# A change to a kernel

A Trainium2 kernel in raw Bass. Each change is traced through the code before it is run; then its result is given, and at the end why.

## The inputs

From the reference program:

~~~python
D_MODEL = 2048
BATCH = 1
SEQ = 256
DEPTH = 1
S5_WIDTH = D_MODEL // 2
S5_GROUP = 16
S5_GROUPS = S5_WIDTH // S5_GROUP
S5_STATE = 64
S5_DT_MIN = 0.001
S5_DT_MAX = 0.1
DN_HEADS = 8
DN_DK = 128
DN_DV = 128
DN_QK_WIDTH = DN_HEADS * DN_DK
DN_V_WIDTH = DN_HEADS * DN_DV
DN_CONV = 4
DN_CHUNK = 64
DN_DT_MIN = 0.001
DN_DT_MAX = 0.1
FFN_DIM = 5632
FFN_CONV = 3
NORM_EPS = 1e-6
OFF_U = S5_WIDTH
OFF_QKV = OFF_U + 2 * DN_QK_WIDTH + DN_V_WIDTH
OFF_Z = OFF_QKV + DN_V_WIDTH
OFF_BETA = OFF_Z + DN_HEADS
OFF_ALPHA = OFF_BETA + DN_HEADS
OFF_GS = OFF_ALPHA + D_MODEL
N_IN = OFF_GS + D_MODEL
SPLITS = [OFF_U, OFF_QKV, OFF_Z, OFF_BETA, OFF_ALPHA, OFF_GS]
GRID_W = 64
CTX_LEN = 256
D_MIX = D_MODEL
D_ATTN = D_MIX // 2
D_RWKV = D_MIX - D_ATTN
HEAD_DIM = 64
N_HEADS_A = D_ATTN // HEAD_DIM
N_KV_HEADS = 4
GQA_GROUP = N_HEADS_A // N_KV_HEADS
WINDOW = 128
BLOCK = 128
BAND = BLOCK + 2 * WINDOW
ROPE_BASE = 10000.0
RWKV_HEAD = 64
N_HEADS_R = D_RWKV // RWKV_HEAD
def setup_inputs(seed=0):
    out = dict(first_inputs(seed))
    for name, value in second_inputs(seed + 1).items():
        if name != "x":
            out[name + "_2"] = value
    return out
def setup_inputs(seed=0):
    import zlib
    import numpy as np
    out = dict(_drawn_inputs(seed))
    spreads = {}
    factors = {'mix_norm_w': 4.271,
     's5_log_dt': 38.352,
     's5_a_re': 64.0,
     's5_a_im': 38.128,
     's5_b_re': 52.584,
     's5_b_im': 54.912,
     's5_c_re': 53.32,
     's5_c_im': 53.736,
     'dn_norm_w': 8.0,
     'ffn_norm_w': 3.855,
     'final_norm_w': 2.742,
     'ada_b_2': 2.781,
     'norm1_g_2': 5.249,
     'norm2_g_2': 26.113,
     'attn_sink_2': 8.0,
     'w_up_2': 13.557,
     'k_k_2': 200.0,
     'k_a_2': 5.173,
     'lnx_g_2': 172.43,
     'lnx_b_2': 200.0,
     'w0_2': 3.664}
    for name, (base, spread) in spreads.items():
        noise = np.random.default_rng([zlib.crc32(name.encode()), seed]).standard_normal(out[name].shape)
        drawn = base * np.exp(spread * noise) if base else spread * noise
        out[name] = jnp.asarray(drawn.astype(out[name].dtype))
    for name, factor in factors.items():
        out[name] = (out[name] * factor).astype(out[name].dtype)
    return out
~~~

## The kernel

This version passes the check below. Parts that the changes do not touch are left out, as marked.

~~~python
import concourse.bass as bass
from concourse import mybir
from contextlib import ExitStack
import numpy as np
F32 = mybir.dt.float32
F32R = mybir.dt.float32r
U32 = mybir.dt.uint32
ALU = mybir.AluOpType
ACT = mybir.ActivationFunctionType
AX = mybir.AxisListType
ds = bass.ds
P = 128
T = 256
# ... lines 14 to 23 left out
PW = PIECE * P
LOOK = 3
# ... lines 26 to 30 left out
class Steps:
    def __init__(self, sem, names):
        self.sem, self.names, self.k = sem, names, 0
    def did(self, name):
        assert self.names[self.k % len(self.names)] == name, (self.names[self.k % len(self.names)], name)
        self.k += 1
        return self.sem
    def at(self, i, name):
        return self.sem, i * len(self.names) + (self.names.index(name) + 1)
    def before(self, i, bodies=1):
        return self.sem, i * (bodies * len(self.names))
PHASES = [("w_in", 18), ("glu", 4), ("dn_proj", 2), ("w_out", 4), ("ffn_up", 22), ("ffn_down", 12),
          ("w_in2", 10), ("w_out2", 4), ("ffn_up2", 22), ("ffn_down2", 12)]
ROUND0, _r = {}, 0
for _n, _c in PHASES:
    ROUND0[_n] = _r
# ... lines 47 to 50 left out
TURN0, _t = {}, 0
for _n, _c in PHASES:
    TURN0[_n] = _t
# ... lines 54 to 65 left out
def program(nc, d):
    ctx = ExitStack()
    with ctx:
        base = (nc.sbuf_base + 63) // 64 * 64
        def sb(name, shape, offset, dt=F32):
            return nc.alloc_sbuf_tensor_at(name, [P] + list(shape), dt, offset=base + int(offset * KB))
        def sem(name):
            return ctx.enter_context(nc.semaphore(name))
        def steps(name, names):
            return Steps(sem(name), names.split())
# ... lines 76 to 80 left out
        ident = sb("ident", [P], 83.5)
# ... lines 82 to 91 left out
        H0, A0, TMP = 87.75, 119.75, 191.75
# ... lines 93 to 95 left out
        def pcol(name, n=0, width=1):
            return par[:, COL[name] + n:COL[name] + n + width]
# ... lines 98 to 103 left out
        ada_row, ada_row_d, ada_row_t = sb("ada_row", [512], TMP + 6), sb("ada_row_d", [512], H0 + 17.25), sb("ada_row_t", [512], 60)
# ... lines 105 to 158 left out
        po = [ctx.enter_context(nc.psum_tensor(f"po{n}", [P, 512], F32)) for n in range(4)]
        pa = [ctx.enter_context(nc.psum_tensor(f"pa{n}", [P, 512], F32)) for n in range(4)]
# ... lines 161 to 164 left out
        hi_ready, lo_ready, used = sem("hi_ready"), sem("lo_ready"), sem("used")
        free = [sem(f"free{n}") for n in range(4)]
# ... lines 167 to 171 left out
        sv = steps("split_dve", "lo0 lo1 lo2 lo3")
# ... lines 173 to 176 left out
        def load_round(sp, src, rnd, n, first=False, chunks=range(4), ring=4):
# ... lines 178 to 182 left out
        def split_hi(act, rnd, k, width=PW, ring=4):
            if k >= 8:
                rnd, k = rnd + 1, k - 8
            if k % 2 == 0:
                act.wait_ge(landed[k // 2], rnd * 16 + 16)
            act.wait_ge(used, rnd * 8 + k - 3)
            act.activation(w_hi[:, k % 4, 0:width], raw[:, k // 2 % ring, (k % 2) * PW:(k % 2) * PW + width],
                           ACT.Copy).then_inc(hi_ready, 1)
        def split_lo(dve, rnd, k, width=PW, ring=4):
            if k >= 8:
                rnd, k = rnd + 1, k - 8
            dve.wait_ge(hi_ready, rnd * 8 + k + 1)
            dve.tensor_tensor(w_lo[:, k % 4, 0:width], raw[:, k // 2 % ring, (k % 2) * PW:(k % 2) * PW + width],
                              w_hi[:, k % 4, 0:width].bitcast(F32), ALU.subtract).then_inc(lo_ready, 1)
        def products(pe, rnd, k, tiles, bank, act_hi, act_lo, first, last, turn=None):
# ... lines 198 to 208 left out
        def project(pe, phase, rounds, act_hi, act_lo, k_tiles, r_off=0, t_off=0, split=None):
            per = 8 if k_tiles == 8 else 4
            with pe.Fori(0, rounds) as i:
                rnd = i + (ROUND0[phase] + r_off)
                for k in range(8):
                    o = k if k_tiles == 8 else k // 2
                    half = 0 if k_tiles == 8 else k % 2
                    turn = None
                    if split is not None and k < 2:
                        pe.wait_ge(*sv.at(split, ("lo1", "lo3")[k]))
                    if half == 0:
                        turn = i * (per // 4) + (TURN0[phase] + t_off + o // 4)
# ... lines 221 to 264 left out
        def split_dve(dve, m, out_lo, out_hi, shift=None):
# ... lines 266 to 275 left out
        def freed(phase, i, per, o, r_off=0):
            return free[o % 4], i * (per // 4) + (TURN0[phase] + r_off + o // 4 + 1)
# ... lines 278 to 280 left out
        def settle(eng):
            eng.sem_inc(settled, 1)
        def quarters(bank):
            return bank[:].rearrange("p (m s) -> p m s", m=4)
        def b4(n):
            return quarters(pa[n])
        ADA_S5, ADA_DN, ADA_ATT = 10, 6, 8
        ada_landed = [sem("ada_landed0"), sem("ada_landed1")]
        ada_used, ada_copied, ada_cols, ada_read = sem("ada_used"), sem("ada_copied"), sem("ada_cols"), sem("ada_read")
# ... lines 290 to 329 left out
        def ada_chunk(pe, m, bank):
            c = m % 4
            pe.wait_ge(ada_landed[m % 2], (m // 2 + 1) * 16)
            w = raw[:, 2 + m % 2, :]
            for t in range(4):
                mm = pe.matmul(bank[32 * t:32 * t + 2, :], cve[:, 4 * c + t, :], w[:, t * 512:t * 512 + 512],
                               start=c == 0, stop=c == 3)
            mm.then_inc(ada_used, 1)
        def ada_columns(pe, b, row, out):
            pe.wait_ge(ada_copied, b + 1)
            for s in range(4):
                mm = pe.matmul(out[:, 2 * s:2 * s + 2], row[:, s * P:s * P + P], ada_sel[:], start=True, stop=True)
            mm.then_inc(ada_cols, 1)
        def ada_act(act, b, row, bank):
            act.wait_ge(ada_used, b * 4 + 4)
            if b:
                act.wait_ge(ada_cols, b)
            act.activation(row[:], bank[:], ACT.Copy).then_inc(ada_copied, 1)
        def ada_dve(dve, b, out):
            dve.wait_ge(ada_cols, b + 1)
            m = out[:, 0:8].rearrange("p (n s) -> p n s", s=2)
            last = dve.tensor_tensor(mod[:, 4 * b:4 * b + 4], m[:, :, 0], pcol("ada_b", 4 * b, 4), ALU.add)
            if b < 8:
                last = dve.tensor_tensor(modc[:, 4 * b:4 * b + 4], m[:, :, 1], pcol("ada_b", 4 * b, 4), ALU.add)
            last.then_inc(ada_read, 1)
# ... lines 355 to 403 left out
            dve.tensor_tensor(w(1), lr, w(0), ALU.mult).then_inc(s5cv.did("p1"), 1)
# ... lines 405 to 409 left out
            dve.tensor_scalar(w(3), w(3), PI_IN, -PI_IN, ALU.min, ALU.max).then_inc(s5cv.did("p2"), 1)
# ... lines 411 to 506 left out
        def s5_dve(dve):
# ... lines 508 to 539 left out
            for n in range(S5_N):
# ... lines 541 to 546 left out
                cos = s_cos[:, b:b + 1, :].broadcast_to([P, 2, T])
                sin = s_sin[:, b, :, :]
# ... lines 549 to 553 left out
                dve.tensor_tensor(s_v[:], pq, cos, ALU.mult).then_inc(s5v.did("v0"), 1)
# ... lines 555 to 676 left out
            dve.tensor_reduce(n_s[S], ident[S, 0:8], AX.X, ALU.add).then_inc(unv.did("s0"), 1)
            dve.wait_ge(*unv.at(0, "s0"))
            dve.tensor_scalar(n_s[S], n_s[S], float(P) - 1.0, 1.0, ALU.mult, ALU.add).then_inc(unv.did("s1"), 1)
# ... lines 680 to 723 left out
        def rows_dve(dve, link):
            g0, g1 = d_g[H8, 0, :], d_g[H8, 1, :]
# ... lines 726 to 886 left out
        DN_TURNS = 27
# ... lines 888 to 898 left out
        def dn_act(act, i):
# ... lines 900 to 906 left out
            for a in range(2):
                for t in range(2):
                    m = a * 2 + t
                    last = act.activation(d_bv[:, m, :], pa[3][:, m * P:m * P + P], ACT.Copy,
                                          scale=d_cols[:, t, 1, 2 * i + a:2 * i + a + 1])
# ... lines 912 to 963 left out
            dve.tensor_tensor(d_kb[:], b2(2), k, ALU.mult).then_inc(dnv.did("kb"), 1)
# ... lines 965 to 981 left out
            dve.tensor_tensor(i_a[:], b4(0), i_a[:], ALU.mult).then_inc(dnv.did("at"), 1)
# ... lines 983 to 1068 left out
        def dn_glu_act(act):
            for i in range(4):
                dn = dn_act(act, i)
                for t in range(DN_TURNS):
# ... lines 1073 to 1075 left out
                    if t >= 6 and t % 6 == 0:
                        k = t // 3 - 1
                        act.wait_ge(used, glu_round(i) * 8 + k + 1)
                        if i or k > 1:
                            act.wait_ge(*glu_v.before(i * 4 + k // 2))
                        act.activation(gsg[:, 0, :], glu_bank(i * 8 + k), ACT.Sigmoid).then_inc(free[k % 4], 1)
# ... lines 1082 to 1084 left out
        def dn_glu_dve(dve):
            for i in range(4):
                dn = dn_dve(dve, i)
                for t in range(DN_TURNS):
# ... lines 1089 to 1091 left out
                    if t >= 7 and t % 6 == 1:
                        k = t // 6 * 2 - 1
                        n = i * 4 + k // 2
                        dve.wait_ge(*freed("glu", i, 8, k))
                        dve.tensor_tensor(gsg[:, 1, :], glu_bank(i * 8 + k - 1), gsg[:, 0, :], ALU.mult)\
                           .then_inc(free[(k - 1) % 4], 1)
                        dve.wait_ge(*freed("glu", i, 8, k - 1))
# ... lines 1099 to 1106 left out
        def dn_glu_pe(pe):
            glu = pieces(pe, "glu", 4, 0, ys_hi, ys_lo, 8, glu_bank, three_banks("glu", 0))
            for i in range(4):
                dn = dn_pe(pe, i)
                for t in range(DN_TURNS):
# ... lines 1112 to 1118 left out
                    if what == "chunk":
                        if b % 4 == 0:
                            pe.wait_ge(ada_read, b // 4)
                        ada_chunk(pe, b, po[3])
                    if what == "columns":
                        ada_columns(pe, b, ada_row_d, po[3])
        xc = sb("xc", [KD, T], A0 + 32)
        T2 = 2 * T
        zkv = sb("zkv", [16, T2], A0 + 32)
        zk, zv = zkv[:, 0:8, :], zkv[:, 8:16, :]
        zl = sb("zl", [2, T2], A0 + 64)
        kv = sb("kv", [4, T2], A0 + 68)
        zg = sb("zg", [2, T], A0 + 76)
# ... lines 1132 to 1147 stand in the diff
        k_s, k_a, k_kd = pair("k_s", [T], H0, 1), pair("k_a", [T], H0 + 2, 1), pair("k_kd", [T], H0 + 4, 1)
        k_cs, k_gi, k_gp = pair("k_cs", [T], H0 + 6, 1), pair("k_gi", [T], H0 + 8, 1), pair("k_gp", [T], H0 + 10, 1)
        k_nt = pair("k_nt", [4, C], H0 + 8, 1)
        k_x, k_bo = k_s[0], k_a[0]
        k_bh, k_kh = pair("k_bh", [T], H0 + 12, 1), pair("k_kh", [T], H0 + 14, 1)
        j_a = {x: pair(f"j_a_{x}", [4, C], H0 + 16 + 2 * n, 1) for n, x in enumerate("cl")}
        j_inv = {x: pair(f"j_inv_{x}", [4, C], H0 + 20 + 2 * n, 1) for n, x in enumerate("cl")}
        j_p, j_work = pair("j_p", [4, C], 76, 1), pair("j_work", [4, C], 78, 1)
        k_ah, k_g = pair("k_ah", [4, T], H0 + 24, 4), pair("k_g", [4, T], R2, 4)
# ... lines 1157 to 1169 left out
        k_kk = sb("k_kk", [T2], R4 + 7)
        k_u = [sb("k_u0", [P], R3 + 7.25), sb("k_u1", [P], R4 + 9)]
        k_S, k_ur = pair("k_S", [P], 84.5, 0.5), pair("k_ur", [P], 85.5, 0.5)
        o_hi = sb("o_hi", [KD, T], H0, F32R)
        o_lo = sb("o_lo", [KD, T], H0 + 16, F32R)
        def order(e):
            return range(NCH) if e == 0 else range(NCH - 1, -1, -1)
        xc_in = sem("xc_in")
        att_in, rwk_in = sem("att_in"), sem("rwk_in")
        k_up_in, k_gate_in = sem("k_up_in"), sem("k_gate_in")
# ... lines 1180 to 1188 stand in the diff
            out = []
            for s in range(NCH):
                for n in per_chunk(s, x == "l" and s == NCH - 1, x == "c" and s == 0):
# ... lines 1192 to 1195 left out
        pre_p = {x: steps(f"pre_p_{x}", "s0 s1 a0 a1 vt bk0 bk1 hd im0 im1 nt0 nt1 hv nv0 nv1 "
                          + lat(x, "bh ab0 ab1 kh ak0 ak1 ") + "sum " + lat(x, "bonus")) for x in "cl"}
        pre_a = {x: steps(f"pre_a_{x}", "s0 s1 a0 a1 vt gi0 gp0 g0 bk0 gi1 gp1 g1 bk1 nv0 nv1 sqrt") for x in "cl"}
# ... lines 1199 to 1212 left out
        X, I, inv_bank = (pa[2], po[2]), (pa[0], po[0], pa[1], po[1]), (pa[3], po[3])
# ... lines 1214 to 1219 left out
        def project2(pe):
            def piece(rnd, k, o, half, wide, turn):
                tiles = [(s, half * 8 + s) for s in range(8)]
                if not wide:
                    return products(pe, rnd, k, tiles, o % 4, h_hi, h_lo, half == 0, half == 1, turn)
                if turn is not None:
                    pe.wait_ge(free[o % 4], turn)
                pe.wait_ge(lo_ready, rnd * 8 + k + 1)
                for n, (s, t) in enumerate(tiles):
                    hi, lo = (w[:, k % 4, s * P:s * P + P] for w in (w_hi, w_lo))
                    for w, part in ((lo, 0), (hi, 1), (hi, 0)):
                        mm = pe.matmul(po[o % 4][:].rearrange("p (s t) -> p s t", s=2), w, hh[:, ::-1, part, t, :],
                                       start=half == 0 and n == 0 and w is lo,
                                       stop=half == 1 and n == 7 and w is hi and part == 0)
                return mm
            def part(rounds, r_off, wide):
                with pe.Fori(0, rounds) as i:
                    for k in range(8):
                        turn = i + (TURN0["w_in2"] + r_off) if k % 2 == 0 else None
# ... lines 1239 to 1245 stand in the diff
                a, b = (slice(None), slice(1, T)), (slice(None), slice(0, T - 1))
            else:
                a, b = (slice(1, T),), (slice(0, T - 1),)
            P0 = (slice(None),)
            dve.tensor_scalar(out, src, ts0[:, n], None, ALU.mult).then_inc(shift_sum, 1)
            dve.wait_ge(shift_sum, at + 1)
            dve.scalar_tensor_tensor(out[P0 + a], src[P0 + b], par[:, ds_of(COL["ts_prev"], n)], out[P0 + a],
                                     ALU.mult, ALU.add).then_inc(shift_sum, 1)
            dve.wait_ge(shift_sum, at + 2)
            dve.scalar_tensor_tensor(out[P0 + b], src[P0 + a], par[:, ds_of(COL["ts_next"], n)], out[P0 + b],
                                     ALU.mult, ALU.add).then_inc(inc, 1)
# ... lines 1257 to 1356 stand in the diff
                if k % 4 == 1 and f == 0:
                    act.wait_ge(*freed(phase, i, 4, k // 2))
                    act.activation(conv_a[:], conv_a[:], ACT.Silu).then_inc(ff_silu, 1)
                if k % 4 == 1 and f == 1:
                    act.wait_ge(used, rnd * 8 + k + 1)
                    act.wait_ge(ff_prod, j + KF)
                    act.activation(conv_a[:], po[k // 2][:, 0:T], ACT.Silu).then_inc(free[k // 2], 1)
                if k % 4 == 3:
                    act.wait_ge(ff_prod, j + (KF * f + 1))
                    settle(act)
                    act.activation(f_hi[:, ds(j, 1), :], conv_v[:], ACT.Copy).then_inc(ff_hi, 1)
            round_act(act, phase, 22, body)
        def ffn_up_dve(dve, phase, f, round_dve, conv):
            def body(i, rnd, k):
# ... lines 1371 to 1373 left out
                if k % 4 == 1 and f == 0:
                    dve.wait_ge(used, rnd * 8 + k + 1)
                    conv(dve, conv_a[:], o, w, 3, at).then_inc(free[o], 1)
                if k % 4 == 3:
                    dve.wait_ge(used, rnd * 8 + k + 1)
                    if f == 0:
                        conv(dve, conv_v[:], o, w, 3, at).then_inc(free[o], 1)
                        dve.wait_ge(*freed(phase, i, 4, o))
# ... lines 1382 to 1384 left out
                    else:
                        dve.wait_ge(*freed(phase, i, 4, o - 1))
                        dve.tensor_tensor(conv_v[:], po[o][:, 0:T], conv_a[:], ALU.mult).then_inc(free[o], 1)
                        dve.wait_ge(*freed(phase, i, 4, o))
                        dve.sem_inc(ff_prod, 1)
                    dve.wait_ge(ff_hi, j + (KF * f + 1))
                    dve.tensor_tensor(f_lo[:, ds(j, 1), :], conv_v[:], f_hi[:, ds(j, 1), :].bitcast(F32),
                                      ALU.subtract).then_inc(ff_lo, 1)
# ... lines 1393 to 1402 left out
        def ffn_down_dve(dve, phase, f, final=False):
            def body(i, final):
                for q in range(24):
                    rnd = i * 3 + (ROUND0[phase] + q // 8)
                    if q % 6 == 5:
                        o = q // 6
                        xt = x[:, ds(i * 4 + o, 1), :]
                        dve.wait_ge(used, rnd * 8 + q % 8 + 1)
                        if f:
                            dve.scalar_tensor_tensor(xt, po[o][:, 0:T], mod[:, ds(i * 4 + (80 + o), 1)], xt,
                                                     ALU.mult, ALU.add).then_inc(free[o], 1)
# ... lines 1414 to 1448 left out
            def tile(j, q, behind=True):
                woven(C=chunk(eng, j, "c", q), V=inverse(eng, j, "l"), P=prep(eng, j + 1, "c", 1 - q),
                      O=post(eng, j - 1, 1 - q) if behind else None)
                woven(C=chunk(eng, j, "l", q), V=inverse(eng, j + 1, "c"), P=prep(eng, j + 1, "l", 1 - q))
# ... lines 1453 to 1471 left out
        def prep_pe(pe, j, x, q):
            A, V, Q = pre_a[x], pre_v[x], pre_p[x]
# ... lines 1474 to 1510 left out
            def heads(swap, bank, w, m):
# ... lines 1512 to 1570 left out
        def prep_act(act, j, x, q):
            A, V, Q = pre_a[x], pre_v[x], pre_p[x]
            U = slot(x, q)
            B = slice(2 * U, 2 * U + 2)
            for n, (out, col) in enumerate(((k_s, "w0"), (k_a, "a0"))):
                for e in range(2):
                    act.wait_ge(*Q.at(j, f"a{e}"))
                    settle(act)
                    act.activation(out[e][:], I[e][:, n * T:n * T + T], ACT.Sigmoid,
                                   bias=par[:, ds(j + (COL[col] + 8 * e), 1)]).then_inc(A.did(f"{'sa'[n]}{e}"), 1)
# ... lines 1581 to 1602 left out
        def prep_dve(dve, j, x, q):
            A, V, Q = pre_a[x], pre_v[x], pre_p[x]
# ... lines 1605 to 1610 left out
            def scale(name, e=0):
                return par[:, ds(j + (COL[name] + 8 * e), 1)]
            def tile(v, h=H):
                return v[:, ds(j, 1), h].rearrange("p a t -> p (a t)")
# ... lines 1615 to 1701 left out
        def chunk_pe(pe, j, x, q):
            A, V, Q = ch_a[x], ch_v[x], ch_p[x]
# ... lines 1704 to 1823 left out
        def post_dve(dve, j, q):
# ... lines 1825 to 1827 left out
            def scale(name):
# ... lines 1829 to 1831 left out
            dve.tensor_tensor(k_y[:], X[1][:, T:T2], k_y[:], ALU.add).then_inc(po_v.did("y1"), 1)
# ... lines 1833 to 1845 left out
            then(dve.tensor_tensor(k_y[:], k_y[:], k_bv[:, q], ALU.add), "add")
# ... lines 1847 to 1850 left out
        def first_keys_dve(dve):
            dve.tensor_scalar(k_kk[:, 0:T], zk[:, 0, 0:T], pcol("k_k"), None, ALU.mult).then_inc(k0v.did("kq"), 1)
# ... lines 1853 to 1857 left out
            dve.reciprocal(k_nrm[:], k_nrm[:]).then_inc(k0v.did("rec"), 1)
# ... lines 1859 to 1867 left out
        def load_ada_att(sp):
            sp.wait_ge(hi_ready, ROUND0["w_out2"] * 8)
            sp.wait_ge(lo_ready, ROUND0["w_out2"] * 8)
            for m in range(4 * (ADA_S5 + ADA_DN), 96):
                ada_load(sp, m)
            sp.wait_ge(*po_v.before(8))
        def block2_sp(sp):
            load_phase(sp, "w_in2", "w_in2", 10)
            load_phase(sp, "w_out2", "w_out2", 4, between=load_ada_att)
            load_phase(sp, "ffn_up2", "ffn_up2", 22)
            load_down(sp, "ffn_down2", "ffn_down2")
            sp.wait_ge(*nv.at(6, "h"))
            sp.dma_start(d["out"], x[:]).then_inc(out_done, 16)
            sp.wait_ge(out_done, 16)
# ... lines 1882 to 1888 stand in the diff
            pool.wait_ge(*atp.before(8))
            for t, n in ((k_masks, "k_masks"), (k_bd, "k_bd"), (k_rst, "k_rst")):
                pool.dma_start(t[:], d[n]).then_inc(rwk_in, 16)
            rk_pool(pool)
        def block2_act(act, round_act):
# ... lines 1894 to 1896 left out
            act.wait_ge(*sv.at(2, "lo3"))
            act.wait_ge(xc_in, 16)
            norm_act(act, 4, xc)
            split_act(act, 3, hc_hi, 4, lambda t: modc[:, t:t + 1])
            def on_kv(i, rnd, k):
                if k % 2:
# ... lines 1903 to 1921 stand in the diff
            act.activation(zg[:, 0, :], zg[:, 0, :], ACT.Sigmoid).then_inc(low_a, 1)
            act.activation(zg[:, 1, :], zg[:, 1, :], ACT.Sigmoid).then_inc(low_a, 1)
            act.wait_ge(*k0v.at(0, "eps"))
            act.activation(k_nrm[:], k_nrm[:], ACT.Sqrt).then_inc(k0a.did("sqrt"), 1)
            rk_act(act)
            act.wait_ge(*po_v.before(8))
            for n, src in enumerate((q, zr)):
                for m in range(2):
                    s = slice(8 * n + 4 * m, 8 * n + 4 * m + 4)
                    act.activation(o_hi[:, s, :], src[:, 4 * m:4 * m + 4, :], ACT.Copy).then_inc(sa.did(f"hi{2 * n + m}"), 1)
# ... lines 1932 to 1939 left out
        def block2_dve(dve, round_dve, conv):
# ... lines 1941 to 1950 left out
            dve.wait_ge(*sv.at(3, "lo3"))
            link(dve.tensor_tensor(ts0[:], pcol("ts_prev", 0, 28), pcol("ts_next", 0, 28), ALU.add))
            link(dve.tensor_scalar(ts0[:], ts0[:], -1.0, 1.0, ALU.mult, ALU.add))
            def shift_round(dst, n0, base_n, at0, wide=True):
                def body(i, rnd, k):
                    if k % 2:
                        o = k // 2
                        dve.wait_ge(used, rnd * 8 + k + 1)
                        w = T2 if wide else T
                        out = dst[:, ds(i * 4 + (n0 + o), 1), :].rearrange("p a t -> p (a t)")
                        shifted(dve, out, po[o][:, 0:w], ds(i * 4 + (base_n + o), 1), wide,
                                i * 8 + (at0 + 2 * o), free[o])
                return body
            def low_round(i, rnd, k):
                if k % 2:
                    o = k // 2
                    dve.wait_ge(used, rnd * 8 + k + 1)
                    out = zl[:, o, :] if o < 2 else zg[:, o - 2, :]
                    n = 16 + o if o < 2 else 24 + o
                    shifted(dve, out, po[o][:, 0:T2 if o < 2 else T], slice(n, n + 1), o < 2, i * 8 + (32 + 2 * o), free[o])
            nothing = lambda i, rnd, k: None
            round_dve(dve, "w_in2", 2, shift_round(zk, 0, 0, 0))
# ... lines 1973 to 1988 stand in the diff
            for n, src in enumerate((q, zr)):
                for m in range(2):
                    s = slice(8 * n + 4 * m, 8 * n + 4 * m + 4)
                    dve.wait_ge(*sa.at(4, f"hi{2 * n + m}"))
                    dve.tensor_tensor(o_lo[:, s, :], src[:, 4 * m:4 * m + 4, :], o_hi[:, s, :].bitcast(F32), ALU.subtract)\
                       .then_inc(sv.did(f"lo{2 * n + m}"), 1)
            def on_out(i, rnd, k):
                if k % 2:
                    o = k // 2
                    xt = x[:, ds(i * 4 + o, 1), :]
                    dve.wait_ge(used, rnd * 8 + k + 1)
                    dve.scalar_tensor_tensor(xt, po[o][:, 0:T], mod[:, ds(i * 4 + (32 + o), 1)], xt,
                                             ALU.mult, ALU.add).then_inc(free[o], 1)
# ... lines 2002 to 2005 left out
            ffn_up_dve(dve, "ffn_up2", 1, round_dve, conv)
            ffn_down_dve(dve, "ffn_down2", 1, True)
            all_freed(dve, "end")
            norm_dve(dve, 6, lambda t: pcol("final2", t), x)
        def block2_pe(pe):
            norm_pe(pe, 3)
            pe.wait_ge(*sv.at(2, "lo3"))
# ... lines 2013 to 2027 stand in the diff
            pe.wait_ge(*k0v.at(0, "sq"))
            pe.matmul(pa[2][:, 0:T], k_bd[:], k_nrm[:], start=True, stop=True).then_inc(k0p.did("sum"), 1)
            pe.wait_ge(*k0v.at(0, "eps"))
            rk_pe(pe)
            project(pe, "w_out2", 4, o_hi, o_lo, 16, split=4)
# ... lines 2033 to 2042 left out
        def load_phase(sp, phase, name, rounds, first=False, between=None, after=None):
# ... lines 2044 to 2049 left out
            elif after is not None:
                load_round(sp, chunk_rows(name), ROUND0[phase], 0, chunks=(0, 1), ring=after)
                sp.wait_ge(ada_used, 4 * (ADA_S5 + ADA_DN))
# ... lines 2053 to 2055 left out
        def load_gates_and_ada(sp):
            w_in = chunk_rows("w_in")
            for n in range(S5_N + 2):
# ... lines 2059 to 2061 left out
                if n == 2:
                    sp.wait_ge(hi_ready, (ROUND0["w_in"] + 10) * 8)
                    sp.wait_ge(lo_ready, (ROUND0["w_in"] + 10) * 8)
# ... lines 2065 to 2067 left out
        def load_glu_and_ada(sp):
            first = 4 * ADA_S5
            at = {b: t for t, (what, b) in DN_ADA.items() if what == "chunk"}
            turn = {("glu", n): DN_TURNS * (n // 4) + 6 * (n % 4) - (19 if n % 4 < 2 else 16) for n in range(16)}
# ... lines 2072 to 2111 left out
        def _(act):
# ... lines 2113 to 2115 left out
            def round_act(act, phase, rounds, body, r_off=0):
                with act.Fori(0, rounds) as i:
                    for k in range(8):
                        split_hi(act, i + (ROUND0[phase] + r_off), k + LOOK)
                        body(i, i + (ROUND0[phase] + r_off), k)
# ... lines 2121 to 2182 left out
        def _(dve):
# ... lines 2184 to 2187 left out
            def round_dve(dve, phase, rounds, body, r_off=0):
                with dve.Fori(0, rounds) as i:
                    for k in range(8):
                        body(i, i + (ROUND0[phase] + r_off), k)
                        split_lo(dve, i + (ROUND0[phase] + r_off), k + LOOK)
            def nothing(i, rnd, k):
# ... lines 2194 to 2330 left out
def constants():
# ... lines 2332 to 2338 left out
    before = same & (t[:, None] < t[None, :])
# ... lines 2340 to 2403 left out
def block2_layout(a, out, parts):
# ... lines 2405 to 2411 left out
    heads = [h for j in range(8) for h in ((j, 4 + j) if j < 4 else (4 + j, 8 + j))]
    q_cols = np.concatenate([np.arange(64) + 64 * h for h in heads])
    r0 = 1536
    sel = lambda lo, n: w[:, lo:lo + n]
# ... lines 2416 to 2422 stand in the diff
    out["ffn_up2"] = tiles(np.concatenate([g["ffn_w1"][0], g["ffn_w3"][0]], 1))[inter]
    out["ffn_down2"] = tiles(g["ffn_w2"][0])
    rk_w = np.zeros((8, P, 4, P), f32)
# ... lines 2426 to 2471 left out
~~~

## The check

Each version is built for the chip and then run in the instruction-level simulator with its race detector on. The run must end, and the outputs must be finite and agree with the reference within bounds. A version can fail by a data race, a semaphore race, a deadlock, NaN or inf, wrong values, a read of memory that it has not written, or a refusal by the build. The simulator fills memory that was never written with NaN and refuses most reads of bytes that still belong to an earlier tile.

## Change 1, to the kernel above

~~~diff
--- before.py
+++ after.py
@@ -1132,16 +1132,16 @@
         zr = sb("zr", [8, T], A0)
         q = sb("q", [8, T], A0 + 8)
         ts0 = sb("ts0", [28], A0 + 78)
-        t_cos = sb("t_cos", [T], H0)
-        t_sin = sb("t_sin", [T], H0 + 1)
-        t_perm = sb("t_perm", [P], H0 + 2)
-        t_rot = sb("t_rot", [T], H0 + 2.5)
-        t_s = sb("t_s", [4, T2], H0 + 4.5)
-        t_v = sb("t_v", [4, T], H0 + 12.5)
-        t_band = sb("t_band", [2, T2], H0 + 16.5)
-        t_pt = sb("t_pt", [4, 4, P], H0 + 20.5)
-        t_dg = sb("t_dg", [4, P], H0 + 28.5)
-        t_st = sb("t_st", [4, 4], H0 + 30.5)
+        t_cos = sb("t_cos", [T], TMP)
+        t_sin = sb("t_sin", [T], TMP + 1)
+        t_perm = sb("t_perm", [P], TMP + 2)
+        t_rot = sb("t_rot", [T], TMP + 2.5)
+        t_v = sb("t_v", [4, T], TMP + 3.5)
+        t_band = sb("t_band", [2, T2], TMP + 7.5)
+        t_dg = sb("t_dg", [4, P], TMP + 11.5)
+        t_st = [sb(f"t_st{e}", [4, 4], TMP + 13.5 + e / 16) for e in range(2)]
+        t_s = [sb(f"t_s{e}", [4, T2], H0 + 8 * e) for e in range(2)]
+        t_pt = sb("t_pt", [4, 4, P], H0 + 16)
         def pair(name, shape, offset, size):
             return [sb(f"{name}{e}", shape, offset + e * size) for e in range(2)]
         R2, R3, R4, RAW = A0 + 16, A0 + 68, A0 + 78.25, 32
@@ -1180,9 +1180,9 @@
         rop = steps("rope_pe", "rot")
         rov = steps("rope_dve", "sin cos add")
         vtp, vta = sem("att_v_pe"), sem("att_v_act")
-        ata = steps("att_act", "p0 p1 p2 p3 e t0 t1 t2 t3 o")
-        atv = steps("att_dve", "s0 s1 s2 s3 m0 m1 m2 m3 c n d den r g0 g1 g2 g3")
-        atp = steps("att_pe", "s0 s1 s2 s3 t0 t1 t2 t3 o")
+        asp, asv = steps("att_s_pe", "s0 s1 s2 s3"), steps("att_s_dve", "s0 s1 s2 s3 m0 m1 m2 m3 c n d")
+        aea, agv = steps("att_e_act", "p0 p1 p2 p3 e"), steps("att_g_dve", "den r g0 g1 g2 g3")
+        atp, ata = steps("att_t_pe", "t0 t1 t2 t3 o"), steps("att_t_act", "t0 t1 t2 t3 o")
         low_a = sem("low_act")
         PERIOD = ("O C V C P O V C V O P C V C O V P C V C P V O C P V C P V C P V C P V C P").split()
         def by_chunk(first, per_chunk, x):
@@ -1239,7 +1239,12 @@
                         piece(i + (ROUND0["w_in2"] + r_off), k, k // 2, k % 2, wide(k // 2), turn).then_inc(used, 1)
             part(5, 0, lambda o: True)
             part(1, 5, lambda o: o < 2)
-            part(4, 6, lambda o: False)
+            under = under_q_pe(pe)
+            for r in range(6, 10):
+                for k in range(8):
+                    turn = r + TURN0["w_in2"] if k % 2 == 0 else None
+                    piece(r + ROUND0["w_in2"], k, k // 2, k % 2, False, turn).then_inc(used, 1)
+                    next(under)
         def shifted(dve, out, src, n, wide, at, inc):
             if wide:
                 out, src = (v.rearrange("p (s t) -> p s t", s=2) for v in (out, src))
@@ -1257,100 +1262,135 @@
         shift_sum = sem("shift_sum")
         def ds_of(col, n):
             return ds(n.start + col, 1) if not isinstance(n, slice) else slice(col + n.start, col + n.start + 1)
-        def rope_pe(pe, n0, tile, count):
-            for j in range(count):
-                pe.wait_ge(*rov.before(n0 + j))
-                pe.matmul(pa[0][:, 0:T], t_perm[:], tile(j), start=True, stop=True).then_inc(rop.did("rot"), 1)
-        def rope_dve(dve, n0, tile, count):
-            for j in range(count):
-                n = n0 + j
-                dve.wait_ge(*rop.at(n, "rot"))
-                dve.tensor_tensor(t_rot[:], pa[0][:, 0:T], t_sin[:], ALU.mult).then_inc(rov.did("sin"), 1)
-                dve.tensor_tensor(tile(j), tile(j), t_cos[:], ALU.mult).then_inc(rov.did("cos"), 1)
-                dve.wait_ge(*rov.at(n, "cos"))
-                dve.tensor_tensor(tile(j), tile(j), t_rot[:], ALU.add).then_inc(rov.did("add"), 1)
-                dve.wait_ge(*rov.at(n, "add"))
-        def att_v_pe(pe):
-            for j in range(2):
-                if j:
-                    pe.wait_ge(vta, j)
-                for n in range(4):
-                    mm = pe.transpose(pa[1][:, n * P:n * P + P], kv[:, 2 + j, n * P:n * P + P], ident[:])
-                mm.then_inc(vtp, 1)
-        def att_v_act(act):
-            for j in range(2):
-                act.wait_ge(vtp, j + 1)
-                act.activation(t_v[:, :, j * P:j * P + P], pa[1][:].rearrange("p (n c) -> p n c", n=4), ACT.Copy)\
-                   .then_inc(vta, 1)
-        def att_pe(pe, b):
-            g = b // 4
-            pe.wait_ge(*atv.before(b))
+        ROPE_AT = {0: 0, 2: 1, 9: 2, 11: 3, 13: 4, 15: 5, 18: 6, 21: 7, 24: 8, 27: 9}
+        VT_AT = {4: 0, 6: 1}
+        def rope_tile(n):
+            return kv[:, n, T:T2] if n < 2 else q[:, n - 2, :]
+        def under_q_pe(pe):
+            for s in range(32):
+                if s in ROPE_AT:
+                    n = ROPE_AT[s]
+                    pe.wait_ge(att_in, 64)
+                    pe.wait_ge(*(freed("w_in2", 0, 4, n, 4) if n < 2 else freed("w_in2", (n - 2) // 4, 4, (n - 2) % 4, 6)))
+                    pe.wait_ge(*rov.before(n))
+                    pe.matmul(pa[0][:, 0:T], t_perm[:], rope_tile(n), start=True, stop=True).then_inc(rop.did("rot"), 1)
+                if s in VT_AT:
+                    j = VT_AT[s]
+                    pe.wait_ge(*freed("w_in2", 0, 4, 2 + j, 4))
+                    if j:
+                        pe.wait_ge(vta, j)
+                    for n in range(4):
+                        mm = pe.transpose(pa[1][:, n * P:n * P + P], kv[:, 2 + j, n * P:n * P + P], ident[:])
+                    mm.then_inc(vtp, 1)
+                yield
+        def under_q_act(act):
+            for s in range(32):
+                if s - 1 in VT_AT:
+                    j = VT_AT[s - 1]
+                    act.wait_ge(vtp, j + 1)
+                    act.activation(t_v[:, :, j * P:j * P + P], pa[1][:].rearrange("p (n c) -> p n c", n=4), ACT.Copy)\
+                       .then_inc(vta, 1)
+                yield
+        def under_q_dve(dve):
+            for s in range(32):
+                if s - 1 in ROPE_AT:
+                    n = ROPE_AT[s - 1]
+                    tile = rope_tile(n)
+                    dve.wait_ge(*rop.at(n, "rot"))
+                    dve.tensor_tensor(t_rot[:], pa[0][:, 0:T], t_sin[:], ALU.mult).then_inc(rov.did("sin"), 1)
+                    dve.tensor_tensor(tile, tile, t_cos[:], ALU.mult).then_inc(rov.did("cos"), 1)
+                    dve.wait_ge(*rov.at(n, "cos"))
+                    dve.tensor_tensor(tile, tile, t_rot[:], ALU.add).then_inc(rov.did("add"), 1)
+                    dve.wait_ge(*rov.at(n, "add"))
+                yield
+        ADA0 = ADA_S5 + ADA_DN
+        def att_scores_pe(pe, b):
             for n in range(4):
                 r, q0 = slice(64 * (n // 2), 64 * (n // 2) + 64), n % 2 * P
-                if b and n == 3:
-                    pe.wait_ge(ada_copied, ADA_S5 + ADA_DN + b)
-                pe.matmul(pa[n][:], q[r, b, q0:q0 + P], kv[r, g, :], start=True, stop=True)\
-                  .then_inc(atp.did(f"s{n}"), 1)
-            pe.wait_ge(*atv.at(b, "s3"))
-            if b:
-                ada_columns(pe, ADA_S5 + ADA_DN + b - 1, ada_row_t, pa[2])
+                if b:
+                    pe.wait_ge(*asv.at(b - 1, f"s{n}"))
+                pe.matmul(pa[n][:], q[r, b, q0:q0 + P], kv[r, b // 4, :], start=True, stop=True)\
+                  .then_inc(asp.did(f"s{n}"), 1)
+        def att_columns_pe(pe, b):
+            pe.wait_ge(*ata.at(b, "o"))
+            ada_columns(pe, ADA0 + b, ada_row_t, po[2])
+        def att_pe(pe, b):
             for n in range(4):
-                if n == 0:
-                    ada_chunk(pe, (ADA_S5 + ADA_DN + b) * 4, pa[3])
-                pe.wait_ge(*atv.at(b, f"g{n}"))
+                if b and n == 0:
+                    pe.wait_ge(ada_copied, ADA0 + b)
+                ada_chunk(pe, (ADA0 + b) * 4 + n, po[3])
+                pe.wait_ge(*agv.at(b, f"g{n}"))
+                if n >= 2:
+                    pe.wait_ge(*ata.at(b, f"t{n - 2}"))
+                elif b:
+                    pe.wait_ge(*ata.at(b - 1, f"t{n + 2}"))
                 for kb in range(4):
-                    mm = pe.matmul(po[n][:, kb * P:kb * P + P], t_s[:, n, kb * P:kb * P + P], t_dg[:, n, :],
+                    mm = pe.matmul(po[n % 2][:, kb * P:kb * P + P], t_s[b % 2][:, n, kb * P:kb * P + P], t_dg[:, n, :],
                                    start=True, stop=True)
                 mm.then_inc(atp.did(f"t{n}"), 1)
-                if n < 3:
-                    ada_chunk(pe, (ADA_S5 + ADA_DN + b) * 4 + n + 1, pa[3])
+            if b:
+                pe.wait_ge(ada_read, ADA0 + b)
             for n in range(4):
                 r, q0 = slice(64 * (n // 2), 64 * (n // 2) + 64), n % 2 * P
                 pe.wait_ge(*ata.at(b, f"t{n}"))
-                vcol = slice((2 * g + n // 2) * 64, (2 * g + n // 2) * 64 + 64)
+                vcol = slice((2 * (b // 4) + n // 2) * 64, (2 * (b // 4) + n // 2) * 64 + 64)
                 for kb in range(4):
-                    mm = pe.matmul(po[0][r, q0:q0 + P], t_v[:, kb, vcol], t_pt[:, n, kb, :],
+                    mm = pe.matmul(po[2][r, q0:q0 + P], t_v[:, kb, vcol], t_pt[:, n, kb, :],
                                    start=kb == 0, stop=kb == 3)
             mm.then_inc(atp.did("o"), 1)
+        def att_exp_act(act, b, heads):
+            st = t_st[b % 2]
+            for n in heads:
+                if n == 0:
+                    act.wait_ge(*asv.at(b, "n"))
+                act.activation(t_s[b % 2][:, n, :], t_s[b % 2][:, n, :], ACT.Exp, bias=st[:, 1, n:n + 1], scale=0.125,
+                               accum_out=st[:, 2, n:n + 1]).then_inc(aea.did(f"p{n}"), 1)
+                if n == 3:
+                    act.wait_ge(*asv.at(b, "d"))
+                    act.activation(st[:, 3, :], st[:, 3, :], ACT.Exp).then_inc(aea.did("e"), 1)
         def att_act(act, b):
-            act.wait_ge(*atv.at(b, "n"))
+            def turned(n):
+                act.wait_ge(*atp.at(b, f"t{n}"))
+                act.activation(t_pt[:, n], quarters(po[n % 2]), ACT.Copy).then_inc(ata.did(f"t{n}"), 1)
+            turned(0)
+            turned(1)
+            if b < 7:
+                att_exp_act(act, b + 1, (0, 1))
+            turned(2)
+            if b < 7:
+                att_exp_act(act, b + 1, (2, 3))
+            turned(3)
+            ada_act(act, ADA0 + b, ada_row_t, po[3])
+            act.wait_ge(*atp.at(b, "o"))
+            act.activation(q[:, b, :], po[2][:, 0:T], ACT.Copy).then_inc(ata.did("o"), 1)
+        def att_scores_dve(dve, b):
+            sink = pcol("sink", 2 * b, 2).unsqueeze(2).broadcast_to([P, 2, 2])
+            st = [t_st[b % 2][:, k, :].rearrange("p (a n) -> p a n", a=2) for k in range(4)]
+            if b > 1:
+                dve.wait_ge(*atp.at(b - 2, "t3"))
             for n in range(4):
-                act.activation(t_s[:, n, :], t_s[:, n, :], ACT.Exp, bias=t_st[:, 1, n:n + 1], scale=0.125,
-                               accum_out=t_st[:, 2, n:n + 1]).then_inc(ata.did(f"p{n}"), 1)
-            act.wait_ge(*atv.at(b, "d"))
-            act.activation(t_st[:, 3, :], t_st[:, 3, :], ACT.Exp).then_inc(ata.did("e"), 1)
+                dve.wait_ge(*asp.at(b, f"s{n}"))
+                dve.tensor_tensor(t_s[b % 2][:, n, :], pa[n][:], t_band[:, n % 2, :], ALU.add).then_inc(asv.did(f"s{n}"), 1)
             for n in range(4):
-                act.wait_ge(*atp.at(b, f"t{n}"))
-                act.activation(t_pt[:, n], quarters(po[n]), ACT.Copy).then_inc(ata.did(f"t{n}"), 1)
-            ada_act(act, ADA_S5 + ADA_DN + b, ada_row_t, pa[3])
-            act.wait_ge(*atp.at(b, "o"))
-            act.activation(q[:, b, :], po[0][:, 0:T], ACT.Copy).then_inc(ata.did("o"), 1)
-        def att_dve(dve, b):
-            sink = pcol("sink", 2 * b, 2).unsqueeze(2).broadcast_to([P, 2, 2])
-            st = [t_st[:, k, :].rearrange("p (a n) -> p a n", a=2) for k in range(4)]
-            if b:
-                dve.wait_ge(*ata.before(b))
+                dve.wait_ge(*asv.at(b, f"s{n}"))
+                dve.tensor_reduce(t_st[b % 2][:, 0, n:n + 1], t_s[b % 2][:, n, :], AX.X, ALU.max).then_inc(asv.did(f"m{n}"), 1)
+            dve.wait_ge(*asv.at(b, "m3"))
+            dve.scalar_tensor_tensor(st[0], st[0], 0.125, sink, ALU.mult, ALU.max).then_inc(asv.did("c"), 1)
+            dve.wait_ge(*asv.at(b, "c"))
+            dve.tensor_scalar(st[1], st[0], -1.0, None, ALU.mult).then_inc(asv.did("n"), 1)
+            dve.tensor_tensor(st[3], sink, st[0], ALU.subtract).then_inc(asv.did("d"), 1)
+        def att_scale_dve(dve, b):
+            st = t_st[b % 2]
+            dve.wait_ge(*aea.at(b, "e"))
+            dve.tensor_tensor(st[:, 2, :], st[:, 2, :], st[:, 3, :], ALU.add).then_inc(agv.did("den"), 1)
+            dve.wait_ge(*agv.at(b, "den"))
+            dve.reciprocal(st[:, 2, :], st[:, 2, :]).then_inc(agv.did("r"), 1)
+            dve.wait_ge(*agv.at(b, "r"))
             for n in range(4):
-                dve.wait_ge(*atp.at(b, f"s{n}"))
-                dve.tensor_tensor(t_s[:, n, :], pa[n][:], t_band[:, n % 2, :], ALU.add).then_inc(atv.did(f"s{n}"), 1)
-            for n in range(4):
-                dve.wait_ge(*atv.at(b, f"s{n}"))
-                dve.tensor_reduce(t_st[:, 0, n:n + 1], t_s[:, n, :], AX.X, ALU.max).then_inc(atv.did(f"m{n}"), 1)
-            dve.wait_ge(*atv.at(b, "m3"))
-            dve.scalar_tensor_tensor(st[0], st[0], 0.125, sink, ALU.mult, ALU.max).then_inc(atv.did("c"), 1)
-            dve.wait_ge(*atv.at(b, "c"))
-            dve.tensor_scalar(st[1], st[0], -1.0, None, ALU.mult).then_inc(atv.did("n"), 1)
-            dve.tensor_tensor(st[3], sink, st[0], ALU.subtract).then_inc(atv.did("d"), 1)
-            dve.wait_ge(*ata.at(b, "e"))
-            dve.tensor_tensor(st[2], st[2], st[3], ALU.add).then_inc(atv.did("den"), 1)
-            dve.wait_ge(*atv.at(b, "den"))
-            dve.reciprocal(st[2], st[2]).then_inc(atv.did("r"), 1)
-            dve.wait_ge(*atv.at(b, "r"))
-            if b:
-                ada_dve(dve, ADA_S5 + ADA_DN + b - 1, pa[2])
-            for n in range(4):
-                dve.tensor_scalar(t_dg[:, n, :], ident[:], t_st[:, 2, n:n + 1], None, ALU.mult)\
-                   .then_inc(atv.did(f"g{n}"), 1)
+                if b:
+                    dve.wait_ge(*atp.at(b - 1, f"t{n}"))
+                dve.tensor_scalar(t_dg[:, n, :], ident[:], st[:, 2, n:n + 1], None, ALU.mult)\
+                   .then_inc(agv.did(f"g{n}"), 1)
         def ffn_up_act(act, phase, f, round_act):
             def body(i, rnd, k):
                 j = i * 2 + k // 4
@@ -1882,7 +1922,7 @@
         def block2_pool(pool):
             pool.wait_ge(*nv.at(2, "h"))
             pool.dma_start(xc[:], d["ctx"]).then_inc(xc_in, 16)
-            pool.wait_ge(used, 8 * ROUND0["w_out2"])
+            pool.wait_ge(*sv.at(3, "lo3"))
             for t, n in ((t_cos, "t_cos"), (t_sin, "t_sin"), (t_perm, "t_perm"), (t_band, "t_band")):
                 pool.dma_start(t[:], d[n]).then_inc(att_in, 16)
             pool.wait_ge(*ata.before(8))
@@ -1903,19 +1943,20 @@
                     act.wait_ge(used, rnd * 8 + k + 1)
                     settle(act)
                     act.activation(kv[:, ds(k // 2, 1), :], po[k // 2][:], ACT.Copy).then_inc(free[k // 2], 1)
-            def on_q(i, rnd, k):
-                if k % 2:
-                    act.wait_ge(used, rnd * 8 + k + 1)
-                    settle(act)
-                    act.activation(q[:, ds(i * 4 + k // 2, 1), :], po[k // 2][:, 0:T], ACT.Copy)\
-                       .then_inc(free[k // 2], 1)
             nothing = lambda i, rnd, k: None
             round_act(act, "w_in2", 4, nothing)
             round_act(act, "w_in2", 1, on_kv, 4)
-            round_act(act, "w_in2", 3, nothing, 5)
-            round_act(act, "w_in2", 2, on_q, 8)
-            act.wait_ge(*rov.before(10))
-            att_v_act(act)
+            round_act(act, "w_in2", 1, nothing, 5)
+            under = under_q_act(act)
+            for r in range(6, 10):
+                for k in range(8):
+                    rnd = r + ROUND0["w_in2"]
+                    split_hi(act, rnd, k + LOOK)
+                    if r < 8 and k % 2:
+                        act.wait_ge(used, rnd * 8 + k + 1)
+                        act.activation(q[:, (r - 6) * 4 + k // 2, :], po[k // 2][:, 0:T], ACT.Copy).then_inc(free[k // 2], 1)
+                    next(under)
+            att_exp_act(act, 0, range(4))
             for b in range(8):
                 att_act(act, b)
             act.activation(zl[:, 0, :], zl[:, 0, :], ACT.Tanh).then_inc(low_a, 1)
@@ -1973,16 +2014,27 @@
             round_dve(dve, "w_in2", 2, shift_round(zv, 0, 8, 16), 2)
             round_dve(dve, "w_in2", 1, nothing, 4)
             round_dve(dve, "w_in2", 1, low_round, 5)
-            round_dve(dve, "w_in2", 2, shift_round(zr, 0, 18, 40, False), 6)
-            round_dve(dve, "w_in2", 2, nothing, 8)
-            dve.wait_ge(att_in, 64)
+            under = under_q_dve(dve)
+            for r in range(6, 10):
+                for k in range(8):
+                    rnd = r + ROUND0["w_in2"]
+                    if r >= 8 and k % 2:
+                        o, n = k // 2, (r - 8) * 4 + k // 2
+                        dve.wait_ge(used, rnd * 8 + k + 1)
+                        shifted(dve, zr[:, n, :], po[o][:, 0:T], slice(18 + n, 19 + n), False, 40 + 2 * n, free[o])
+                    next(under)
+                    split_lo(dve, rnd, k + LOOK)
             all_freed(dve, "w_out2")
-            rope_dve(dve, 0, lambda j: kv[:, j, T:T2], 2)
-            rope_dve(dve, 2, lambda j: q[:, j, :], 8)
-            dve.wait_ge(vta, 2)
+            att_scores_dve(dve, 0)
+            att_scale_dve(dve, 0)
             for b in range(8):
-                att_dve(dve, b)
-            ada_dve(dve, ADA_S5 + ADA_DN + 7, pa[2])
+                if b < 7:
+                    att_scores_dve(dve, b + 1)
+                if b:
+                    ada_dve(dve, ADA0 + b - 1, po[2])
+                if b < 7:
+                    att_scale_dve(dve, b + 1)
+            ada_dve(dve, ADA0 + 7, po[2])
             dve.wait_ge(rwk_in, 48)
             first_keys_dve(dve)
             rk_dve(dve)
@@ -2013,15 +2065,17 @@
             norm_pe(pe, 4)
             pe.wait_ge(*sv.at(3, "lo3"))
             project2(pe)
-            pe.wait_ge(att_in, 64)
             all_freed(pe, "w_out2")
-            rope_pe(pe, 0, lambda j: kv[:, j, T:T2], 2)
-            rope_pe(pe, 2, lambda j: q[:, j, :], 8)
-            att_v_pe(pe)
+            pe.wait_ge(*rov.before(10))
             pe.wait_ge(vta, 2)
+            att_scores_pe(pe, 0)
             for b in range(8):
+                if b < 7:
+                    att_scores_pe(pe, b + 1)
+                if b:
+                    att_columns_pe(pe, b - 1)
                 att_pe(pe, b)
-            ada_columns(pe, ADA_S5 + ADA_DN + 7, ada_row_t, pa[2])
+            att_columns_pe(pe, 7)
             pe.wait_ge(low_a, 3)
             pe.wait_ge(ada_read, 24)
             pe.wait_ge(rwk_in, 48)
@@ -2416,7 +2470,7 @@
     k0, v0, l0 = r0 + 1024, r0 + 2048, r0 + 3072
     pad = np.zeros((D, 96), f32)
     out["w_in2"] = tiles(np.concatenate([
-        sel(k0, 1024), sel(v0, 1024), sel(1024, 512), sel(l0, 416), pad, sel(r0, 1024), w[:, q_cols]], 1))
+        sel(k0, 1024), sel(v0, 1024), sel(1024, 512), sel(l0, 416), pad, w[:, q_cols], sel(r0, 1024)], 1))
     w_out = g["w_out"][0]
     out["w_out2"] = tiles(np.concatenate([w_out[q_cols], w_out[1024:]], 0))
     inter = np.stack([np.arange(KF), np.arange(KF) + KF], 1).reshape(-1)
~~~

### Trace

1. The diff by hunk.
   - Layout: `t_cos`, `t_sin`, `t_perm`, `t_rot`, `t_v`, `t_band`, `t_dg`, `t_st` move from H0 to TMP. `t_s` becomes two tiles at H0, and `t_pt` sits at H0+16.
   - Semaphores: `ata/atv/atp` are split into `asp, asv, aea, agv, atp, ata`.
   - `project2`: the last four rounds are unrolled and interleaved with `under_q_pe`.
   - Rope, V transpose and attention are rewritten. They use `pa[0]` and `pa[1]` for rope and V, `pa[0..3]` for scores, `po[0..1]` for transposes, `po[2]` for output and columns, `po[3]` for ada.
   - `block2_pool`: the four constant DMAs now wait for `sv.at(3, "lo3")` instead of `used` at `8 * ROUND0["w_out2"]`.
   - ACT: `on_q` goes; q is copied in rounds 6 and 7, with `under_q_act` woven in.
   - DVE: zr is shifted in rounds 8 and 9, with `under_q_dve` woven in, then the pipelined attention loop.
   - PE: the `att_in` wait moves into `under_q_pe`.
   - Host: the q columns now precede the r columns.

2. Shift count. The old `at` for zr was `i * 8 + (40 + 2 * o)`; the new one is `40 + 2 * n` with n = (r-8)*4 + k//2. For r=8, k=1 both give 40; for r=9, k=7 both give 54. The ts column was 18 + 4i + o and is now 18 + n. These are equal, and the host column order matches q in rounds 6-7 and r in rounds 8-9.

3. Interleave. Each generator yields 32 times and is advanced 4*8 = 32 times, so none runs out. Rope n=2 is at PE s=2 and waits on `freed("w_in2", 0, 4, 0, 6)`, which ACT's copy at s=1 increments. Rope n=9 at s=27 waits for q tile 7, copied at s=15. DVE answers at s=1, 3, 10, ..., 28. The matmul of rope n waits on `rov.before(n)`, so `pa[0]` is not overwritten early. No cycle here.

4. Attention pipeline, b=0 and 1. PE issues scores 0, then scores 1, each waiting on `asv.at(0, "s{n}")`, which DVE posts on evacuating scores 0. ACT does exp 0 after `asv.at(0, "n")`, and DVE scale 0 waits on `aea.at(0, "e")`. PE `att_pe(0)` then has its `g{n}`.
   - At b=1, PE scores 2 need `asv.at(1, "s{n}")`, posted by DVE after scale 0. Columns 0 need `ata.at(0, "o")`, which ACT posts after exp 1; exp 1's own waits are only on DVE scores 1.
   - DVE scores 2 reuse `t_s[0]` after `atp.at(0, "t3")`.
   - Last trip: `att_columns_pe(pe, 7)` waits on `ata.at(7, "o")`, and `ada_dve(dve, ADA0 + 7, po[2])` closes it. No cycle found.

5. Banks. `po[2]` holds output b, then columns b. Output b+1 waits on `ada_read` at ADA0+b+1, which `ada_dve` of block b raises by bringing the count there. Columns b wait on `ata` "o", so ACT has read the output. `po[3]` chunks of b wait on `ada_copied`. `po[0..1]` reuse is gated by `ata` t{n}. These are closed by the printed waits.

6. Layout in KiB, from `H0, A0, TMP = 87.75, 119.75, 191.75`. TMP - A0 = 72, so TMP is A0+72. What already lives there during `w_in2`?
   - `kv = sb("kv", [4, T2], A0 + 68)`: 4*512*4 bytes = 8 KiB, A0+68 to A0+76, which is TMP-4 to TMP+4. Tiles 0 and 1 end at TMP; tile 2 is TMP to TMP+2 and tile 3 is TMP+2 to TMP+4.
   - `zg = sb("zg", [2, T], A0 + 76)`: 2 KiB, TMP+4 to TMP+6.
   - `ts0 = sb("ts0", [28], A0 + 78)`: 112 bytes from TMP+6.
   The new tiles: `t_cos` TMP to TMP+1, `t_sin` TMP+1 to TMP+2, `t_perm` TMP+2 to TMP+2.5, `t_rot` TMP+2.5 to TMP+3.5, `t_v` TMP+3.5 to TMP+7.5.
   So `t_cos` and `t_sin` lie on `kv[:, 2]`, `t_perm` and `t_rot` on `kv[:, 3]`, and `t_v` on the end of `kv[:, 3]`, all of `zg`, and `ts0`. Lines 93 to 158 are partly left out; no printed line rebinds A0 or TMP between the two sets.

7. Are the lifetimes disjoint all the same? Round 4: `act.activation(kv[:, ds(k // 2, 1), :], po[k // 2][:], ACT.Copy)` at k=5 and k=7 writes kv tiles 2 and 3. They are read by `pe.transpose(pa[1]..., kv[:, 2 + j, ...], ident[:])` at s=4 and s=6 of round 6. The Pool DMAs write `t_cos`, `t_sin` and `t_perm` any time after `sv.at(3, "lo3")`, before round 0 of `w_in2`. The constants are read through rope n=9 at s=28. Lifetimes overlap in full.

8. Is anything ordering the DMA write with ACT's kv write? ACT waits on `used`, which comes from PE; PE started `project2` after the same `sv.at(3, "lo3")`. The DMA's only completion signal is `att_in`, and its first printed wait is `pe.wait_ge(att_in, 64)` in round 6, after kv is written. The DMA engine page of the Trainium skill states that only the full completion increment shows the data landed. Neither write follows the other by any semaphore, so two writers to the same bytes are unordered: a data race, on every schedule. The old code had these tiles at H0 and issued them after all of `w_in2`.

9. Values as well. If the DMA lands first, V overwrites cos, sin and the permutation; if it lands later, V is lost. DVE's `t_rot` write at s=1 also falls in `kv[:, 3]` before its transpose at s=6. PE's read there is the later access; the waits chain through `rov` only when rope n=1 is issued at s=2, so the clobber is certain.

10. `t_v` on `ts0`: ts0 begins 2560 bytes into `t_v`, which is n=2, c=128, so the j=1 write at ACT s=7 replaces all 28 scales before DVE reads them in rounds 8 and 9. `zg`, written in round 5, is destroyed too and read later by the Sigmoid. These would give wrong values on a chip, or a read that the simulator refuses.

11. Weighing. The pipeline and counts hold, but the relocated tiles share bytes with live `kv`, `zg` and `ts0`. The first to be met is the unordered pair of the constants' DMA and ACT's round-4 copy into `kv[:, 2]` and `kv[:, 3]`, before any output is compared. Wrong values on a chip, or a read that the simulator refuses, come behind it. The forecast is a data race.

Verdict before the run: it fails with a data race (chance of passing: 4 in 100).

### Result

The version failed with a data race.

~~~text
RaceCondition: Single-core race (core 0)
WRITE(kv_132) without proper synchronization with prior op WRITE(t_cos_137) that updates att_in to 16, but this WRITE only waited on att_in >= 0. The prior op is SDMA packets on SWDGE queue 0 (qPoolDynamic) engines 0,1,2,3,4,5,6,7,8,9,10,11,12,13,14,15 (#20 on engine 0).
Prior Instruction I-1230 :  PL DMACopy wait:S[split_dve]>=16 out=[dt.float32@t_cos_137_set:[[256, 128], [1, 256]]] in=[dt.float32@t_cos_set:[[256, 128], [1, 256]]] queue=qPoolDynamic mode=Copy oob_is_err=True cce_op=AluOpType.bypass single_packet=False ant_dge_precooked=False  update:S[att_in]+=16
Current Instruction I-3044 : ACT Activation out=[dt.float32@kv_132_set+1024:[[2048, 128], [1, 512]]] in=[dt.float32@po2_set:[[512, 128], [1, 512]], 0, 1, 0] func=ActivationFunctionType.Copy  update:S[free2]++1
~~~

## Trying a fix

Steps 6 to 8 found it: `kv_132_set+1024` is `kv[:, 2]`, under `t_cos_137`, whose DMA waits only `split_dve` 16. The whole relocated group needs bytes clear of `kv`, `zg` and `ts0`; `A0 + 16` likely frees once round 5 stops reading the context operand, so loading must wait for that.

~~~diff
--- before.py
+++ after.py
@@ -1133,12 +1133,12 @@
         q = sb("q", [8, T], A0 + 8)
         ts0 = sb("ts0", [28], A0 + 78)
-        t_cos = sb("t_cos", [T], TMP)
-        t_sin = sb("t_sin", [T], TMP + 1)
-        t_perm = sb("t_perm", [P], TMP + 2)
-        t_rot = sb("t_rot", [T], TMP + 2.5)
-        t_v = sb("t_v", [4, T], TMP + 3.5)
-        t_band = sb("t_band", [2, T2], TMP + 7.5)
-        t_dg = sb("t_dg", [4, P], TMP + 11.5)
-        t_st = [sb(f"t_st{e}", [4, 4], TMP + 13.5 + e / 16) for e in range(2)]
+        t_cos = sb("t_cos", [T], A0 + 16)
+        t_sin = sb("t_sin", [T], A0 + 17)
+        t_perm = sb("t_perm", [P], A0 + 18)
+        t_rot = sb("t_rot", [T], A0 + 18.5)
+        t_v = sb("t_v", [4, T], A0 + 19.5)
+        t_band = sb("t_band", [2, T2], A0 + 23.5)
+        t_dg = sb("t_dg", [4, P], A0 + 27.5)
+        t_st = [sb(f"t_st{e}", [4, 4], A0 + 29.5 + e / 16) for e in range(2)]
         t_s = [sb(f"t_s{e}", [4, T2], H0 + 8 * e) for e in range(2)]
         t_pt = sb("t_pt", [4, 4, P], H0 + 16)
@@ -1923,5 +1923,5 @@
             pool.wait_ge(*nv.at(2, "h"))
             pool.dma_start(xc[:], d["ctx"]).then_inc(xc_in, 16)
-            pool.wait_ge(*sv.at(3, "lo3"))
+            pool.wait_ge(used, 8 * (ROUND0["w_in2"] + 6))
             for t, n in ((t_cos, "t_cos"), (t_sin, "t_sin"), (t_perm, "t_perm"), (t_band, "t_band")):
                 pool.dma_start(t[:], d[n]).then_inc(att_in, 16)
~~~

The group ends at A0+29.625, between `q`, which ends at A0+16, and `zkv`, which starts at A0+32. PE's count after round 5 orders the DMAs behind the wide reads, and PE issues those rounds without needing `att_in`, so no cycle appears. The risks are the left-out placement of `hh`, likely H0 to A0+32, another left-out tenant of those bytes, and an attention fault that the first race hid. Passing is likely. Chance of passing: 82 in 100.

The patched version passed the check.

The run confirms, in the simulator and not on a chip, that the relocation cures the overlap: the group no longer shares bytes with `kv`, `zg` or `ts0`. It gives up a load that may start together with `w_in2`, as the constants now wait until its round 5 is done, but it keeps the rope under the last four rounds. The placement of `hh` was a guess at left-out lines; the pass shows no conflict at `A0 + 16` but does not test the new wait alone.

## Why change 1 failed

Two tiles may share bytes only if, each time the bytes change hands, the code orders the last use by one before the first write by the other. Here nothing did: `t_cos` lay on `kv[:, 2]`, and no wait ordered its DMA against ACT's copy into that tile, as the printed offsets and waits show. In the earlier passing kernel the constants lay at H0 and were loaded after `used` reached `8 * ROUND0["w_out2"]`.

A chip would compute wrong values too: the page "DMA: Bandwidth & Descriptors" of the Trainium skill says that only the full completion increment shows landed data, and in either order values of V or the constants are lost.

The trace in hindsight. Steps 6 to 8 decided it. Step 3 is false in "Rope n=2 is at PE s=2": `ROPE_AT` gives s=2 to n=1, and n=2 comes at s=9; its finding of no cycle does not depend on this. Step 7 is false where it puts the Pool DMAs' writes "before round 0 of `w_in2`": no wait puts them there, and PE starts `project2` after the same `sv.at(3, "lo3")`. The overlap does not depend on it, and step 8 rightly treats the writes as unordered. The second faults in steps 9 and 10 follow from the printed offsets, but the run stopped before it could show them; the patched version has none of them. Step 6 noted left-out lines, and the failing run settles that doubt. The pass of the patched version supports the pipeline and counts of steps 2 to 5 in the simulator.

To carry over. When a change moves tiles to a new base or starts their load earlier, turn every base into one common origin and compare each byte range with the buffers that may be live between the first write and the last read. Where ranges meet, look for the waits that order one buffer's uses against the other's.
